# A change to a kernel

A Trainium2 kernel in Tile. Each change is traced through the code before it is run; then its result is given, and at the end why.

## The inputs

From the reference program:

~~~python
D_MODEL = 2048
BATCH = 1
SEQ = 512
DEPTH = 1
DEC_BATCH = 1
DEC_SEQ = 64
PAST_LEN = 1024
CHUNK = 64
MIX_WIDTH = D_MODEL
GLA_WIDTH = MIX_WIDTH // 2
GLA_HEADS = 4
GLA_DV = GLA_WIDTH // GLA_HEADS
GLA_DK = GLA_DV // 2
GLA_GATE_RANK = 16
GLA_GATE_NORM = 16.0
GDN_WIDTH = MIX_WIDTH - GLA_WIDTH
GDN_HEADS = 8
GDN_DV = GDN_WIDTH // GDN_HEADS
GDN_DK = 128
GDN_CONV = 4
GDN_CONV_DIM = 2 * GDN_HEADS * GDN_DK + GDN_WIDTH
D_FF = 5632
FFN_CONV = 3
N_MOD = 6
EPS = 1e-6
IN_SIZES = (GLA_HEADS * GLA_DK, GLA_HEADS * GLA_DK, GLA_WIDTH, GLA_WIDTH, GLA_GATE_RANK,
            GDN_HEADS * GDN_DK, GDN_HEADS * GDN_DK, GDN_WIDTH, GDN_WIDTH, GDN_HEADS, GDN_HEADS)
D_IN = sum(IN_SIZES)
IN_OFFSETS = tuple(int(v) for v in np.cumsum(IN_SIZES)[:-1])
kernel_name = 'hymba_gla_gdn_convglu_adaln_stream'
~~~

The reference program's inputs, by name, type and shape:

~~~text
x_prompt: float32 [1, 512, 2048]
x_sample: float32 [1, 64, 2048]
c_prompt: float32 [1, 2048]
c_sample: float32 [1, 2048]
state_gla: float32 [1, 1, 4, 128, 256]
state_gdn: float32 [1, 1, 8, 128, 128]
state_gdn_conv: float32 [1, 1, 3, 3072]
state_ffn_conv: float32 [1, 1, 2, 5632]
w_ada: float32 [1, 2048, 12288]
b_ada: float32 [1, 12288]
norm1: float32 [1, 2048]
w_in: float32 [1, 2048, 7200]
gla_wg: float32 [1, 16, 512]
gla_bg: float32 [1, 512]
gla_norm: float32 [1, 256]
gdn_conv_w: float32 [1, 4, 3072]
gdn_a_log: float32 [1, 8]
gdn_dt_bias: float32 [1, 8]
gdn_norm: float32 [1, 128]
w_out: float32 [1, 2048, 2048]
norm2: float32 [1, 2048]
w_up: float32 [1, 2048, 11264]
ffn_conv_w: float32 [1, 3, 5632]
ffn_conv_b: float32 [1, 5632]
w_down: float32 [1, 5632, 2048]
final_norm: float32 [2048]
~~~

## The kernel

This version passes the check below. Parts that the changes do not touch are left out, as marked.

~~~python
from contextlib import ExitStack, nullcontext
import numpy as np
import concourse.bass as bass
import concourse.tile as tile
from concourse import mybir
F32 = mybir.dt.float32
F32R = mybir.dt.float32r
I32 = mybir.dt.int32
AF = mybir.ActivationFunctionType
ALU = mybir.AluOpType
PSUM = bass.MemoryType.PSUM
DRAM = bass.MemoryType.DRAM
P = 128
D = 2048
KD = 16
TP, TS = 512, 64
HP, HS, HT = 256, 32, 288
NFF = 44
EPS = 1e-6
HZ, ZS = 290, 258
X_AT = (1, 2, 3, 4, 5)
AHEAD, JOB_AHEAD = 80, 80
JOB_RATE, ADA_RATE = 1.0, 0.72
TICK_US, HOP_US, DMA_US, ISSUE_US = 0.795, 0.25, 2.6, 0.5
ADA_BACKLOG, ADA_CREDIT = 1.0, 200.0
OP_US = {"V": (0.12, 1 / 960.0), "A": (0.10, 1 / 960.0), "G": (0.45, 1 / 400.0)}
ADA_AHEAD = 3
LATE = 3
N_EARLY = 4
N_EXTRA = 24
N_HRAW = 9
N_RAW = 6
# ... lines 33 to 39 stand in the diff
B11, T1, T2, B21, T3, B22, T4 = range(7)
LEVELS = (1, 2, 4, 8, 16, 32, 64)
def _pair_mask(s):
    r = np.arange(P)
    same = (r[:, None] // (2 * s)) == (r[None, :] // (2 * s))
    m = same & ((r[:, None] // s) % 2 == 0)
    return m[:, (r // s) % 2 == 1].astype(np.float32)
def _shape_constants():
    r = np.arange(P)
    bd = (r[:, None] // 64) == (r[None, :] // 64)
# ... lines 50 to 76 left out
class Kern:
    def __init__(self, tc, ctx, i, o):
        self.tc, self.nc, self.ctx, self.i, self.o = tc, tc.nc, ctx, i, o
        self.n = 0
        self.cp = ctx.enter_context(tc.tile_pool(name="cp", bufs=1, side="left"))
# ... lines 82 to 96 left out
    def name(self, s):
        self.n += 1
        return f"{s}_{self.n}"
# ... lines 100 to 107 left out
    def junk(self):
        if not self.scrap:
            self.scrap.append(self.kp.tile([P, P], F32, name="scrap"))
# ... lines 111 to 113 left out
    def rsqrt(self, out, src, n, parts=P):
        self.tv.tensor_scalar_add(out[:parts, :n], src[:parts, :n], EPS)
        self.pool.tensor_tensor(out[:parts, :n], out[:parts, :n], self.mhalf[:parts, :n], op=ALU.pow)
# ... lines 117 to 129 left out
    def gdn(self, qF, kF, x, gain, hcols, gb, s0, s_out, o_put, last_level):
# ... lines 131 to 139 left out
        for b in range(4):
            A.activation(dl[:, b], gb[:, b], AF.Relu, bias=ngcol[:, b:b + 1])
            A.activation(du[:, b], gb[:, b], AF.Relu, bias=gcol[:, b:b + 1], scale=-1.0)
        A.activation(dl, dl, AF.Exp, scale=-1.0)
        A.activation(du, du, AF.Exp, scale=-1.0)
# ... lines 145 to 154 left out
        for b in range(4):
            A.activation(junk, kps[:, b], AF.Square, accum_out=ss[:, b:b + 1])
            A.activation(kT[:, b], kps[:, b], AF.Copy, scale=wk[:, b:b + 1])
        yield from self.until()
        yield from self.rsqrt_steps(kt[:, 0], ss, 4)
        V.tensor_tensor(kt[:, 1], kt[:, 0], kt[:, 0], op=ALU.mult)
        V.tensor_tensor(kt[:, 0], kt[:, 0], beta, op=ALU.mult)
        V.tensor_tensor(kt[:, 2], kt[:, 1], nbe, op=ALU.mult)
        V.tensor_tensor(kt[:, 1], kt[:, 1], nbeta, op=ALU.mult)
        yield from self.until()
        for b in range(4):
            A.activation(dl[:, b], dl[:, b], AF.Copy, scale=kt[:, 1, b:b + 1])
# ... lines 167 to 181 left out
        V.tensor_tensor(a, ps, dl, op=ALU.mult)
# ... lines 183 to 186 left out
        V.tensor_tensor(du, ps, du, op=ALU.mult)
        V.tensor_tensor(qF, qF, gb, op=ALU.mult)
# ... lines 189 to 195 left out
        for s in (16, 32):
# ... lines 197 to 201 left out
            V.tensor_tensor(pm.rearrange("p (b n) -> p b n", b=4), ps[:, :256].rearrange("p (b n) -> p b n", b=4),
                            mask4(c[f"p{s}"]), op=ALU.mult)
# ... lines 204 to 207 left out
            V.tensor_tensor(uh, uh, row4(ps[:, :256], s), op=ALU.add)
            yield from self.hop()
            if s < last_level:
                A.activation(half(t, s, 0), half(self.transpose4(u), s, 0), AF.Copy)
# ... lines 212 to 226 left out
        for b in range(4):
            A.activation(vb[:, b], vps[:, b], AF.Copy, scale=kt[:, 0, b:b + 1])
# ... lines 229 to 231 left out
        for b in range(4):
            parts = [(0, P, st)] if not pair else [(0, 64, s0[2 * b]), (64, P, s0[2 * b + 1])]
            if parts[0][2] is not None:
                ps, r = self.bank(), self.half()
                for lo, hi, s_ in parts:
                    T.matmul(ps[lo:hi, :P], kF[:, b, lo:hi], s_, start=True, stop=True)
                V.scalar_tensor_tensor(r, ps[:, :P], kt[:, 2, b:b + 1], vb[:, b], op0=ALU.mult, op1=ALU.add)
# ... lines 239 to 245 left out
            A.activation(w, ps[:, :P], AF.Copy)
            yield from self.hop()
            for n, (lo, hi, s_) in enumerate(parts):
# ... lines 249 to 253 left out
                else:
                    e = self.g_egs[:, 2 * b + n:2 * b + n + 1] if pair else egl[:, b:b + 1]
                    V.scalar_tensor_tensor(sn, s_, e, ps[:, :P], op0=ALU.mult, op1=ALU.add)
# ... lines 257 to 260 left out
            if parts[0][2] is None:
                T.matmul(ps[:, :P], du[:, b], w, start=True, stop=True)
            else:
                T.matmul(ps[:, :P], du[:, b], w, start=True, stop=False)
                for lo, hi, s_ in parts:
                    T.matmul(ps[lo:hi, :P], qF[:, b, lo:hi], s_, start=False, stop=True)
            A.activation(ops[:, b], ps[:, :P], AF.Copy, scale=rq[:, b:b + 1])
# ... lines 268 to 272 left out
        for b in range(4):
            A.activation(junk, ops[:, b], AF.Square, scale=float(P) ** -0.5, accum_out=ss[:, b:b + 1])
        yield from self.until()
        yield from self.rsqrt_steps(rr, ss, 4)
        for b in range(4):
            A.activation(ops[:, b], ops[:, b], AF.Copy, scale=rr[:, b:b + 1])
        yield from self.hop()
        fps = self.transpose4(ops)
        A.activation(kF, fps, AF.Copy, scale=gain)
        yield from self.until()
        yield from self.wait_for(x, "gate")
        V.tensor_tensor(kF, kF, x["gate"](), op=ALU.mult)
        yield from self.hop()
        o_put(kF)
    def charge(self, key, n, extra=0.0):
        base, per = OP_US[key]
        start = max(self.free[key], self.now + HOP_US, self.chain or 0.0)
        self.free[key] = end = start + base + per * n + extra
        if self.chain is not None:
            self.chain = end
# ... lines 293 to 300 left out
    def wait_for(self, x, name):
        while name not in x or self.now < x[name, "at"]:
# ... lines 303 to 305 left out
    def timed(self, f, *a):
        old, self.chain = self.chain, self.now
        r = f(*a)
        end, self.chain = self.chain + HOP_US, old
        return r, end
# ... lines 311 to 314 left out
    def until(self):
        while self.now < self.chain + HOP_US:
# ... lines 317 to 322 left out
    def inverse16(self, a, work):
# ... lines 324 to 339 left out
        for i in range(1, 15):
            rest = slice(i + 1, 16)
            sh = [32, 15 - i, i]
            G.tensor_tensor(xt[:, rest, :i], xx[:, rest, i:i + 1].to_broadcast(sh), xx[:, i:i + 1, :i].to_broadcast(sh), op=ALU.mult)
            G.tensor_tensor(xx[:, rest, :i], xx[:, rest, :i], xt[:, rest, :i], op=ALU.add)
# ... lines 345 to 357 left out
        for w, x in enumerate((t, u)):
            self.tv.tensor_tensor(x.rearrange("p b (n j) -> p b n j", n=8), cm[:, w].unsqueeze(2).to_broadcast(sh),
                                    c["bd16"].rearrange("p (n j) -> p n j", n=8).unsqueeze(1).to_broadcast(sh), op=ALU.mult)
        yield from self.hop()
        return u, t
    def gla(self, nb, qF, kF, g, x, s0, s_out, o_put):
# ... lines 364 to 374 left out
        V.tensor_tensor(at, ps, self.bc4(c["ident"], nb), op=ALU.mult)
        yield
        for s in LEVELS:
            if pair and s == 64:
                continue
# ... lines 380 to 384 left out
            V.tensor_tensor(ev[:, :, 0], ref, gv[:, :, 0], op=ALU.subtract)
            V.tensor_tensor(ev[:, :, 1], gv[:, :, 1], ref, op=ALU.subtract)
            A.activation(e, e, AF.Exp, scale=1.0 / 16.0)
# ... lines 388 to 391 left out
            V.tensor_tensor(qc.rearrange("p (n s) -> p n s", s=s), qv[:, :, 1], ev[:, :, 1], op=ALU.mult)
            kv = kF.rearrange("p b t -> p (b t)").rearrange("p (n h s) -> p n h s", h=2, s=s)
            V.tensor_tensor(ev[:, :, 0], kv[:, :, 0], ev[:, :, 0], op=ALU.mult)
# ... lines 395 to 404 left out
        A.activation(qd, g, AF.Exp, scale=1.0 / 16.0)
        yield from self.until()
        V.tensor_tensor(qd, qd, qF, op=ALU.mult)
# ... lines 408 to 411 left out
        V.tensor_tensor(kd.rearrange("p (n s) -> p n s", s=seg),
                        gs[:, :, seg - 1:seg].to_broadcast([P, nseg, seg]), gs, op=ALU.subtract)
        yield from self.until()
        A.activation(kd, kd, AF.Exp, scale=1.0 / 16.0)
        yield from self.until()
        kd3 = kd.rearrange("p (b t) -> p b t", b=nb)
        V.tensor_tensor(kd3, kd3, kF, op=ALU.mult)
        egl = self.small(4)
        A.activation(egl[:, :nseg].unsqueeze(2), gs[:, :, seg - 1:seg], AF.Exp, scale=1.0 / 16.0)
        kT = self.m()[:, :w].rearrange("p (b t) -> p b t", b=nb)
        yield from self.hop()
        A.activation(kT, self.transpose4(kd3, nb), AF.Copy)
# ... lines 424 to 427 left out
        ons = [self.m()[:, :512].rearrange("p (b t) -> p b t", b=2) for _ in range(nb // 2)]
        st = None
        for b in range(nb):
            if b % 2 == 0:
                ops = self.bank().rearrange("p (b t) -> p b t", b=2)
            parts = [(0, P, st)] if not pair else [(0, 64, s0[2 * b]), (64, P, s0[2 * b + 1])]
            first = parts[0][2] is None
            T.matmul(ops[:, b % 2], at[:, b], vT[b], start=True, stop=first)
            if not first:
                for lo, hi, s_ in parts:
                    T.matmul(ops[lo:hi, b % 2], qd[:, b, lo:hi], s_, start=False, stop=True)
            for n, (lo, hi, s_) in enumerate(parts):
# ... lines 440 to 444 left out
                else:
                    sc = 2 * b + n if pair else b
                    V.scalar_tensor_tensor(sn, s_, egl[:, sc:sc + 1], ps[:, :256], op0=ALU.mult, op1=ALU.add)
# ... lines 448 to 451 left out
            A.activation(junk, ops[:, b % 2], AF.Square, scale=1.0 / 16.0, accum_out=ss[:, b:b + 1])
            if b % 2 == 1:
                yield from self.until()
                yield from self.rsqrt_steps(rr[:, b - 1:b + 1], ss[:, b - 1:b + 1], 2)
                V.tensor_tensor(ons[b // 2], ops, self.col4(rr[:, b - 1:b + 1], 256), op=ALU.mult)
# ... lines 457 to 459 left out
        for f in range(2):
# ... lines 461 to 463 left out
            A.activation((qd, kd3)[f], ps[:, :w].rearrange("p (b t) -> p b t", b=nb), AF.Copy, scale=self.vec("gla_norm", f))
            yield
        yield from self.until()
        for f in range(2):
            dst = (qd, kd3)[f]
            yield from self.wait_for(x, f"gate{f}")
            V.tensor_tensor(dst, dst, x[f"gate{f}"](), op=ALU.mult)
# ... lines 471 to 473 left out
    def later(self, at, f):
        self.due.append((at, f))
    def run_due(self):
        while self.due and self.due[0][0] <= self.now:
            self.due.pop(0)[1]()
    def fewer(self, n):
        while sum(j[0].__name__ == "gdn" for j in self.jobs) > n:
            yield WAIT
    def start(self, gen, at=0.0):
        self.jobs.append([gen, max(at, self.now)])
    def spawn(self, gen):
        self.tasks.append([gen, self.now])
        self.run_tasks(self.tasks[-1:])
    def run_tasks(self, tasks):
        for j in tasks:
            self.chain = j[1]
            done = next(j[0], self) is self
            j[1], self.chain = self.chain, None
            if done:
                self.tasks.remove(j)
    def tick(self):
# ... lines 495 to 498 left out
        while self.at_job >= 1:
# ... lines 500 to 502 left out
        while self.at_ada >= 1 and self.free["V"] - self.now < ADA_BACKLOG:
            r = next(self.ada, self)
# ... lines 505 to 507 left out
    def job_step(self):
        for j in list(self.jobs):
            self.chain = j[1]
            r = next(j[0], self)
# ... lines 512 to 516 left out
    def drain(self):
        while self.jobs or self.tasks:
# ... lines 519 to 522 left out
    def mm6(self, ps, wh, wl, act, start, stop, halves=((0, HT), (1, HT)), bank=None):
# ... lines 524 to 527 left out
                T.matmul(ps[:, h if bank is None else bank, :n], wh, x[:, h, :n], start=f, stop=False)
        for h, n in halves:
            T.matmul(ps[:, h if bank is None else bank, :n], wl, ah[:, h, :n], start=False, stop=stop)
    def gemm(self, ps, src, acts, order=None, tick=lambda: None):
        n, i = len(acts), 0
        for k0 in order or range(0, n, 8):
            k1 = min(n, k0 + 8)
            wh, wl = self.wtile(src(k0, k1))
            for k in range(k0, k1):
                self.mm6(ps, wh[:, k - k0], wl[:, k - k0], acts[k], i == 0, i == n - 1)
                tick()
# ... lines 539 to 553 stand in the diff
        return hh, hl
    def hslot(self, tag, shape):
        return self.hp.tile(shape, F32, tag=tag, name=self.name("hs"))
    def load_vectors(self):
        nc, i = self.nc, self.i
        rows = lambda a: a.rearrange("(n p) -> n p", p=P)
        rows2 = lambda a: a.rearrange("i (n p) -> i n p", p=P).rearrange("i n p -> (i n) p")
        groups = [
            [("c0", rows(i["c_prompt"][0]), 16), ("c1", rows(i["c_sample"][0]), 16)],
            [("b_ada", rows(i["b_ada"][0]), 96), ("norm1", rows(i["norm1"][0]), 16), ("norm2", rows(i["norm2"][0]), 16)],
# ... lines 564 to 595 left out
    def split(self, pool, src, tag, w, bufs, raw=None):
# ... lines 597 to 602 left out
        with self.tc.high_priority(offset=AHEAD):
            nc.sync.dma_start(raw[:, :n_].rearrange("p (k n) -> p k n", k=k), src)
            self.ta.activation(hi[:, :n_], raw[:, :n_], AF.Copy)
            self.tv.tensor_tensor(lo[:, :n_], raw[:, :n_], hi[:, :n_].bitcast(F32), op=ALU.subtract)
# ... lines 607 to 609 left out
    def head(self, pool):
        nc, i = self.nc, self.i
        V, A, T = nc.vector, nc.scalar, nc.tensor
        xT = pool.tile([P, KD, 2, HT], F32, tag="xT", bufs=1, name="xT")
        places = [f"h{c}{k}" for k in range(15, 4, -1) for c in "hl"]
# ... lines 615 to 617 left out
        def x_load(b):
            n = P if b < 4 else TS
            xt[b] = [slot() for _ in range(4)]
            for q in range(4):
                f = slice(q * 512, (q + 1) * 512)
                nc.sync.dma_start(xt[b][q][:n], i["x_prompt"][0, b * P:(b + 1) * P, f] if b < 4 else i["x_sample"][0, :, f])
        def x_square(b):
            n = P if b < 4 else TS
            ms[b] = pool.tile([P, 8], F32, tag="ms4", bufs=2, name=self.name("ms4"))
            for q in range(4):
                A.activation(junk[:n], xt[b][q][:n], AF.Square, scale=float(D) ** -0.5, accum_out=ms[b][:n, q:q + 1])
                squared.append(last())
        def x_norm(b):
            n, m = P if b < 4 else TS, ms[b]
            V.tensor_reduce(m[:n, 4:5], m[:n, 0:4], axis=mybir.AxisListType.X, op=ALU.add)
# ... lines 633 to 637 left out
        def x_turn(b, middle):
            n = P if b < 4 else TS
            per = 4 if b < 4 else 8
            for k0 in range(0, KD, per):
# ... lines 642 to 647 left out
                put = (lambda o, x: A.activation(o, x, AF.Copy)) if even else V.tensor_copy
                ahead = 4 * b + (8 if k0 // per < 2 else 10)
                with self.tc.issue_after(squared[min(len(squared), ahead) - 1]):
                    if b < 4:
                        put(xT[:, k0:k0 + per, b // 2, (b % 2) * P:(b % 2 + 1) * P], ps.rearrange("p (k t) -> p k t", k=per))
                    else:
                        for h in range(2):
                            put(xT[:, k0:k0 + per, h, HP:HT], ps.rearrange("p (k h t) -> p k h t", k=per, h=2)[:, :, h])
# ... lines 656 to 672 left out
        self.mod = self.cp.tile([P, 6, KD, 2], F32, name="mod")
        s1 = self.cp.tile([P, KD, 2], F32, name="s1")
        hraw = self.hraw = lambda: pool.tile([P, 1024], F32, tag="hraw", bufs=N_HRAW, name=self.name("hraw"))
        todo = [(g, mi, k0) for g in range(len(GROUPS)) for mi in (1, 0) for k0 in range(0, KD, 4)]
        got = {}
        per_tile = lambda g: 4 if GROUPS[g][1] == 2 else 2
        def ada_ahead(n):
            for j in range(len(got), min(n, len(todo))):
                g, mi, k0 = todo[j]
                (m0, nm), per = GROUPS[g], per_tile(g)
                c0, w = mi * D + m0 * P, nm * P
                got[j] = [hraw()[:, :per * w].rearrange("p (k n) -> p k n", k=per) for _ in range(4 // per)]
# ... lines 685 to 687 left out
        def ada_fill():
            while len(got) < len(todo):
# ... lines 690 to 696 left out
        def modulation(g):
            (m0, nm), per = GROUPS[g], per_tile(g)
            w = nm * P
            for n in range(8 * g, 8 * g + 8):
                _, mi, k0 = todo[n]
# ... lines 702 to 705 left out
                    with self.tc.issue_after(last) if k == 0 else nullcontext():
                        T.matmul(ps[32 * k:32 * k + 32, :w], cs[:, k0 + k], got[n][k // per][:, k % per], start=(k0 == 0), stop=(k0 == KD - 4))
                    last = nc.cur_bb.bb.instructions[-1]
                summed[:] = [last]
                got[n] = None
                ada_fill()
                if k0 + 4 < KD:
                    yield
                    continue
                rw = pool.tile([P, 512], F32, tag="rw", bufs=1, name=self.name("rw"))
# ... lines 716 to 721 stand in the diff
                self.put_mod(mi, m0, m, nm)
                if mi == 1:
                    self.scale_mod(s1, 1, "norm1", m0, nm)
        pairs = [(g, e) for g in range(len(GROUPS)) for e in range(0, len(EARLY), 2)]
        self.h, raws = [], {}
        def w_ahead(n):
# ... lines 728 to 733 stand in the diff
        x_load(4)
        ada_ahead(4)
        v_load(1)
        ada_ahead(7)
        w_ahead(1)
        nar = self.narrow_load(*GROUPS[0])
        x_square(0)
        x_norm(0)
        x_scale(0)
        x_square(1)
        for b in range(5):
            if b < 4:
                x_norm(b + 1)
            if b < 3:
                x_square(b + 2)
            x_turn(b, (lambda b=b: x_scale(b + 1)) if b < 4 else None)
            if b > 0:
# ... lines 751 to 756 stand in the diff
        late = [lambda g=g: v_turn(g) for g in range(2, 7)]
# ... lines 758 to 768 stand in the diff
            mods = iter(()) if end else modulation(g + 1)
            units = nm * len(EARLY)
            done = stepped = 0
            def product(e, j, k):
# ... lines 773 to 781 stand in the diff
                if e == 0:
                    for k in ks:
                        if k == len(self.h):
                            make(k)
                        self.mm_narrow(k, nar[:, k - m0])
                        for j in range(2):
                            product(e, j, k)
                        if k == ks[1]:
                            w_ahead(3 * g + 3)
                    if end:
                        raw = self.xr()
                        self.ps_nar = raw[:, :2 * HT].rearrange("p (h t) -> p h t", h=2)
                        V.tensor_copy(self.ps_nar[:64], ps_nar[:64, :, :HT])
                    for j in range(2):
                        self.sum_early(j, g, ps[j], accs[j])
                    continue
                for j in range(2):
                    if e == 4 and not end and j == 0:
                        nar = self.narrow_split(pool, self.narrow_load(*GROUPS[g + 1]))
                    for k in ks:
                        if e == 4 and not end and j == 1 and k - m0 < 2:
                            make(len(self.h))
                        product(e, j, k)
                        if g == 0 and e == 4:
                            v_load(2 + 2 * j + k)
                        if g == 1 and e == 2 and late:
                            late.pop(0)()
                        if k == ks[1] and j == 0:
                            w_ahead(3 * g + e // 2 + 3)
                    self.sum_early(e + j, g, ps[j], accs[e + j])
            if g == 0:
                v_load(6)
            for _ in mods:
                pass
    def pair_load(self, offs, k0, n):
        raw, w = self.raw(), n * P
        for e, off in enumerate(offs):
            self.nc.sync.dma_start(raw[:, e * w:(e + 1) * w].rearrange("p (k n) -> p k n", k=n), self.w_in(off)(k0, k0 + n))
        return raw
    def pair_split(self, raw, n):
        nc, w = self.nc, n * P
        hi, lo = [self.wq.tile([P, 1024], F32R, tag="w" + c, bufs=3, name=self.name("w" + c))[:, :2 * w] for c in "hl"]
        with self.tc.high_priority(offset=AHEAD):
            nc.scalar.activation(hi, raw[:, :2 * w], AF.Copy)
            nc.vector.tensor_tensor(lo, raw[:, :2 * w], hi.bitcast(F32), op=ALU.subtract)
        return [[x[:, e * w:(e + 1) * w].rearrange("p (k n) -> p k n", k=n) for x in (hi, lo)] for e in range(2)]
    def sum_early(self, e, g, ps, acc):
        nc = self.nc
        name, _, h = EARLY[e]
        sc = Q_SCALE if name == "aq" else 1.0
        if g == 0:
            nc.scalar.activation(acc, ps[:, :, :HT], AF.Copy, scale=sc)
            return
        out = acc
        if g == len(GROUPS) - 1 and name == "q":
            out = self.ps_q0 = self.xr()[:, :2 * HT].rearrange("p (h t) -> p h t", h=2)
        nc.vector.scalar_tensor_tensor(out, ps[:, :, :HT], sc, acc, op0=ALU.mult, op1=ALU.add)
        if g == len(GROUPS) - 1 and name != "q":
            nc.sync.dma_start(self.halves(self.early[name, h]), acc[:, :, :HP])
            nc.sync.dma_start(self.halves(self.sd[name][:, h * TS:(h + 1) * TS]), acc[:, :, HP:])
    def put_mod(self, mi, k0, m, n=4):
        self.nc.vector.tensor_tensor(
            self.mod[:, mi, k0:k0 + n], m,
            self.vec("b_ada", mi * KD + k0, n).unsqueeze(2).to_broadcast([P, n, 2]), op=ALU.add)
    def scale_mod(self, out, mi, norm, k0, n=4):
        self.nc.vector.scalar_tensor_tensor(
            out[:, k0:k0 + n], self.mod[:, mi, k0:k0 + n], 1.0,
            self.vec(norm, k0, n).unsqueeze(2).to_broadcast([P, n, 2]), op0=ALU.add, op1=ALU.mult)
# ... lines 850 to 854 left out
    def pause(self, at):
        while self.now < at:
            yield WAIT
    def ada_sum(self, blk, acc):
# ... lines 859 to 866 left out
        _, at = self.timed(self.ta.activation, rows, ps[:, :256], AF.Copy)
# ... lines 868 to 871 left out
    def ada_blocks(self, blocks, accs):
# ... lines 873 to 875 left out
        for n, (blk, k0) in enumerate(todo):
            while len(got) < min(len(todo), n + 1 + (1 if self.ending else ADA_AHEAD)):
                j = len(got)
                own = lambda: self.ap.tile([P, 1024], F32, tag="aw", bufs=2, name=self.name("aw"))
                got.append(self.ada_load(*todo[j], self.xr if j % 2 and not self.ending else own))
# ... lines 881 to 885 left out
            for k in range(2):
                for s in range(2):
# ... lines 888 to 890 left out
                    else:
                        V.scalar_tensor_tensor(acc[s], w[:, k], col, acc[s], op0=ALU.mult, op1=ALU.add)
# ... lines 893 to 905 left out
    def narrow_split(self, pool, src):
# ... lines 907 to 909 left out
        nc.scalar.activation(s[:, :, 0:32], r, AF.Copy)
        nc.vector.tensor_tensor(s[:, :, 32:64], r, s[:, :, 0:32].bitcast(F32), op=ALU.subtract)
        return s
    def mm_narrow(self, k, w):
        T = self.nc.tensor
        for n, x in enumerate(self.h[k]):
            for h in range(2):
                T.matmul(self.ps_nar[:NW, h, :HT], w, x[:, h], start=(k == 0 and n == 0), stop=(k == KD - 1 and n == 1))
    def narrow(self, pool):
# ... lines 919 to 921 left out
        V.tensor_copy(na[:, :TP].rearrange("p (h t) -> p h t", h=2), self.ps_nar[:64, :, :HP])
        V.tensor_copy(na[:, TP:].rearrange("p (h t) -> p h t", h=2), self.ps_nar[:64, :, HP:HT])
# ... lines 924 to 944 left out
        A.activation(beta, br, AF.Exp, scale=-1.0)
# ... lines 946 to 948 left out
        V.tensor_tensor(ar, ar, dt, op=ALU.add)
        A.activation(y, ar, AF.Abs)
        A.activation(y, y, AF.Exp, scale=-1.0)
# ... lines 952 to 954 left out
        V.tensor_scalar(w, w, -1.0, 1e-30, op0=ALU.add, op1=ALU.max)
        V.reciprocal(w, w)
        V.tensor_tensor(w, w, y, op=ALU.mult)
        V.tensor_tensor(ln, ln, w, op=ALU.mult)
        V.scalar_tensor_tensor(ln, ar, 0.0, ln, op0=ALU.max, op1=ALU.add)
        V.scalar_tensor_tensor(ln, ln, -1.0, al, op0=ALU.mult, op1=ALU.mult)
# ... lines 961 to 979 left out
        V.tensor_tensor(self.g_wk[:, :32], last[:, :32], cum[:, :32], op=ALU.subtract)
        V.tensor_tensor(self.g_wk[:64, 32:36], last[:64, 36:40], cum[:64, 32:36], op=ALU.subtract)
        V.tensor_tensor(self.g_wk[64:, 32:36], last[64:, 32:36], cum[64:, 32:36], op=ALU.subtract)
        A.activation(self.g_wk, self.g_wk, AF.Exp)
        A.activation(self.g_nbe, cum, AF.Exp)
        V.scalar_tensor_tensor(self.g_nbe, self.g_nbe, -1.0, beta, op0=ALU.mult, op1=ALU.mult)
# ... lines 986 to 1006 left out
    def gdn_conv(self, ps, t, dst, name, h, done):
# ... lines 1008 to 1010 left out
        A.activation(cb[:, 3:515].rearrange("p (h t) -> p h t", h=2), ps[:, :, :HP], AF.Copy)
        V.tensor_copy(cb[:, 518:582].rearrange("p (h t) -> p h t", h=2), ps[:, :, HP:HT])
        V.tensor_copy(cb[:, 515:518], self.vmap["st_conv"].rearrange("p (i t) -> p t i", i=3)[:, t])
        A.activation(acc[:, :579], cb[:, 0:579], AF.Copy, scale=self.vec("gdn_conv_w", t))
        yield from self.until()
        for j in range(1, 4):
            V.scalar_tensor_tensor(acc[:, :579], cb[:, j:j + 579], self.vec("gdn_conv_w", 24 * j + t), acc[:, :579],
                                   op0=ALU.mult, op1=ALU.add)
        end = self.chain
        V.tensor_copy(self.cs[:, :, :, t], cb[:, 512:646].rearrange("p (s c) -> p s c", s=2)[:, :, 0:3])
        self.chain = end
        yield from self.until()
        A.activation(dst, acc[:, 0:512], AF.Silu)
        end = self.chain
        self.put_s(name, h, lambda s: A.activation(s, acc[:, 515:579], AF.Silu))
        done(end + HOP_US)
    def put_o(self, k, t):
        self.nc.sync.dma_start(self.od[k][:, :, :HP], t.rearrange("p b t -> p (b t)").rearrange("p (h t) -> p h t", h=2))
    def put_os(self, ks, t):
        for n, k in enumerate(ks):
            self.nc.sync.dma_start(self.od[k][:, :, HP:HT], t[:, n].rearrange("p (h t) -> p h t", h=2))
    def halves(self, ap):
        return ap.rearrange("p (h t) -> p h t", h=2)
    def gdn_heads(self):
# ... lines 1035 to 1042 left out
        def qk(h):
# ... lines 1044 to 1049 left out
            self.start(self.gdn(q, k, x, self.vec("gdn_norm", 0), slice(4 * h, 4 * h + 4),
# ... lines 1051 to 1053 left out
        def vg(h, x):
# ... lines 1055 to 1057 left out
            _, at = self.timed(A.activation, self.halves(gt), ps[:, :, :HP], AF.Silu)
            self.put_s("g", h, lambda t: A.activation(self.halves(t), ps[:, :, HP:HT], AF.Silu))
# ... lines 1060 to 1063 left out
        for h in range(8):
            if h < 7:
                xs.append(qk(h + 1))
# ... lines 1067 to 1074 left out
    def gdn_samples(self):
# ... lines 1076 to 1084 left out
        yield from self.gdn(q, k, x,
                          self.vec("gdn_norm", 0), slice(32, 36), self.decays(self.gd[32:36]), _States(self, "state_gdn", P),
# ... lines 1087 to 1104 left out
    def gla_gate(self, h, g, done):
# ... lines 1106 to 1108 left out
        parts = ((g, y, 0, TP, P), (gss, ys, TP, TS, TS))
        pss = [self.bank() for _ in parts]
        for ps, (z, t, c0, n, seg) in zip(pss, parts):
            T.matmul(ps[:, :n], self.wg[:, h * P:(h + 1) * P], self.na[:, c0:c0 + n], start=True, stop=True)
        for ps, (z, t, c0, n, seg) in zip(pss, parts):
            V.tensor_scalar_add(z, ps[:, :n], self.vec("gla_bg", h))
        yield from self.until()
        for z, t, c0, n, seg in parts:
            A.activation(t, z, AF.Abs)
        for z, t, c0, n, seg in parts:
            A.activation(t, t, AF.Exp, scale=-1.0)
        for z, t, c0, n, seg in parts:
            A.activation(t, t, AF.Ln, bias=one[:, 0:1])
        self.slower("A", 2.6)
        yield from self.until()
        for z, t, c0, n, seg in parts:
            V.scalar_tensor_tensor(t, z, 0.0, t, op0=ALU.min, op1=ALU.subtract)
            scan = lambda out, b: V.tensor_tensor_scan(out, one[:, :seg], t[:, b:b + seg], 0.0, op0=ALU.mult, op1=ALU.add)
# ... lines 1127 to 1131 left out
        done(self.chain + HOP_US)
    def gla_heads(self):
# ... lines 1134 to 1136 left out
        for h in range(4):
            self.ending = h == 3
            qk, x = [], {}
            for name, off, sc in (("aq", OFF_AQ, Q_SCALE), ("ak", OFF_AK, 1.0)):
                if (name, h) in self.early:
                    t = self.m("qkv")
                    self.nc.sync.dma_start(t, self.early[name, h])
                    qk.append(b4(t))
                    continue
                ps = self.in_tile(off + h * P)
                t = self.m("qkv")
                A.activation(self.halves(t), ps[:, :, :HP], AF.Copy, scale=sc)
                self.put_s(name, h, lambda t: A.activation(self.halves(t), ps[:, :, HP:HT], AF.Copy, scale=sc))
                qk.append(b4(t))
# ... lines 1151 to 1157 left out
            vT = [self.m().rearrange("p (b t) -> p b t", b=2) for _ in range(2)]
            for f in range(2):
                ps = self.in_tile(OFF_AV + h * 256 + f * P)
                t = self.m("qkv")
                _, at = self.timed(A.activation, self.halves(t), ps[:, :, :HP], AF.Copy)
                self.put_s(f"av{f}", h, lambda t: A.activation(self.halves(t), ps[:, :, HP:HT], AF.Copy))
                def turn(t=t, f=f, vT=vT, x=x, h=h):
                    tp = self.transpose4(b4(t))
                    for b in range(2):
                        _, at = self.timed(A.activation, vT[b][:, :, f * P:(f + 1) * P], tp[:, 2 * b:2 * b + 2], AF.Copy)
# ... lines 1168 to 1172 left out
            for f in range(2):
                ps = self.in_tile(OFF_AR + h * 256 + f * P, (8, 0) if h == 3 and f == 1 else None)
                gt = self.m("gt")
                _, at = self.timed(A.activation, self.halves(gt), ps[:, :, :HP], AF.Silu)
                self.put_s(f"ar{f}", h, lambda t: A.activation(self.halves(t), ps[:, :, HP:HT], AF.Silu))
# ... lines 1178 to 1180 left out
    def residual(self, ps, x1, gain):
        for c, z, q in ((slice(0, HP), slice(0, HP), 0), (slice(HP, HT), slice(ZS, HZ), 1)):
            self.tv.scalar_tensor_tensor(x1[:, :, z], ps[:, :, c], gain[:, q:q + 1], x1[:, :, z],
                                                op0=ALU.mult, op1=ALU.add)
    def load_o(self, k, place):
        nc = self.nc
        raw = (self.xr, self.raw)[k % 2]()
        r = raw[:, :2 * HT].rearrange("p (h t) -> p h t", h=2)
        nc.sync.dma_start(r, self.od[k])
        hh, hl = place()
        nc.scalar.activation(hh, r, AF.Copy)
        nc.vector.tensor_tensor(hl, r, hh.bitcast(F32), op=ALU.subtract)
        return hh, hl
# ... lines 1194 to 1196 left out
    def x_tile(self, m):
# ... lines 1198 to 1200 left out
        n = slice(m * P, (m + 1) * P)
        nc.sync.dma_start(raw[:, :512].rearrange("p (b t) -> p b t", b=4), i["x_prompt"][0, :, n].rearrange("(b p) n -> p b n", p=P))
        nc.sync.dma_start(raw[:TS, 512:512 + P], i["x_sample"][0, :, n])
        nc.gpsimd.memset(t[:, :, HP:ZS], 0.0)
        ps = self.transpose4(raw[:, :512].rearrange("p (b t) -> p b t", b=4))
        nc.scalar.activation(t[:, :, :HP], ps.rearrange("p (h b) t -> p h (b t)", h=2), AF.Copy)
        ps = self.bank()
        nc.tensor.transpose(ps[:, :TS], raw[:TS, 512:512 + P], self.c["ident"][:TS, :TS])
        nc.scalar.activation(t[:, :, ZS:], self.halves(ps[:, :TS]), AF.Copy)
        return t
    def x_place(self, m):
        return self.hp, f"h{'hl'[m % 2]}{m // 2}"
# ... lines 1213 to 1220 left out
    def norm_tile(self, m, first):
        nc = self.nc
        A, x = nc.scalar, self.x1[m]
        if first:
            A.activation(self.sq, x, AF.Square)
        else:
            t = self.xr()[:, :2 * HZ].rearrange("p (h t) -> p h t", h=2)
            A.activation(t, x, AF.Square)
            nc.vector.tensor_tensor(self.sq, self.sq, t, op=ALU.add)
        nc.sync.dma_start(self.xd[m], x)
        for c, q in ((slice(0, HP), 0), (slice(ZS, HZ), 1)):
            A.activation(x[:, :, c], x[:, :, c], AF.Copy, scale=self.s2[:, m, q:q + 1])
        nc.gpsimd.tensor_copy(x[:, 0, HP:ZS], self.mod[:, 3, m])
    def parts(self, j):
# ... lines 1235 to 1241 left out
    def split_z(self, hi, lo, src):
        self.nc.scalar.activation(hi, src, AF.Copy)
        self.nc.vector.tensor_tensor(lo, src, hi.bitcast(F32), op=ALU.subtract)
    def pair_early(self, j):
        V = self.nc.vector
        b11, b12, b21, b22 = self.parts(j)
        self.put(B11, j, b11)
        V.tensor_tensor(b11, b12, b11, op=ALU.subtract)
        self.put(T1, j, b11)
        t = self.xr()[:, :HZ]
        V.tensor_tensor(t, b22, b12, op=ALU.subtract)
        V.tensor_tensor(b12, b22, b11, op=ALU.subtract)
# ... lines 1254 to 1256 left out
        V.tensor_tensor(b21, b21, b12, op=ALU.subtract)
# ... lines 1258 to 1260 left out
    def pair_begin(self, j):
        V = self.nc.vector
        b11, b12, b21, b22 = self.parts(j)
        self.put(B11, j, b11)
        V.tensor_tensor(b11, b12, b11, op=ALU.subtract)
        V.tensor_tensor(b12, b22, b12, op=ALU.subtract)
    def pair_late(self, c, j):
        V = self.nc.vector
        t1, t3, b21, b22 = self.parts(j)
        if c == T2:
# ... lines 1271 to 1273 left out
            V.tensor_tensor(t2, b22, t1, op=ALU.subtract)
# ... lines 1275 to 1277 left out
        elif c == B21:
            self.put(B21, j, b21)
            V.tensor_tensor(self.t2s[j], b21, self.t2s[j], op=ALU.subtract)
# ... lines 1281 to 1288 left out
    def norm_end(self):
# ... lines 1290 to 1297 left out
        V.tensor_scalar(rs[:w, :5], ps[:w, :5], 1.0 / D, EPS, op0=ALU.mult, op1=ALU.add)
        nc.gpsimd.tensor_tensor(rs[:w, :5], rs[:w, :5], self.mhalf[:w, :5], op=ALU.pow)
        dg = self.ub.tile([P, 5, w], F32, tag="ca", name=self.name("dg"))
        V.tensor_tensor(dg[:w], self.c["ident"][:w, :w].unsqueeze(1).to_broadcast([w, 5, w]),
                        rs[:w, :5].unsqueeze(2).to_broadcast([w, 5, w]), op=ALU.mult)
        rb = self.rb = self.sq
        dv = dg.rearrange("p b t -> p (b t)")
        for h in range(2):
            ps = self.bank()
            T.matmul(ps[:, :HZ], self.c["ones"][:w], dv[:w, h * HZ:(h + 1) * HZ], start=True, stop=True)
            A.activation(rb[:, h], ps[:, :HZ], AF.Copy)
        nc.gpsimd.memset(rb[:, :, HP:ZS], 1.0)
# ... lines 1310 to 1317 left out
    def up_split(self, src):
        hi, lo = [self.wq.tile([P, 1024], F32R, tag="w" + c, bufs=3, name=self.name("w" + c))
                  .rearrange("p (k n) -> p k n", k=NPAIR) for c in "hl"]
        self.nc.scalar.activation(hi, src, AF.Copy)
        self.nc.vector.tensor_tensor(lo, src, hi.bitcast(F32), op=ALU.subtract)
# ... lines 1323 to 1326 left out
    def up_first(self, t):
        s1 = self.a[t, "s1"] = self.up_s(1)
        self.nc.vector.tensor_tensor(s1, self.a[t, "a21"], self.a[t, "a22"], op=ALU.add)
    def up_prep(self, t, c):
# ... lines 1331 to 1336 left out
        elif c == 1:
            w = self.up_split(g("s1"))
            s2 = a[t, "s2"] = self.up_s(2)
            with self.tc.issue_after(self.split_of):
                V.tensor_tensor(s2, g("s1"), g("a11"), op=ALU.subtract)
# ... lines 1342 to 1347 left out
        elif c == 4:
            V.tensor_tensor(g("a21"), g("a11"), g("a21"), op=ALU.subtract)
# ... lines 1350 to 1352 left out
        elif c == 5:
            V.tensor_tensor(g("s2"), g("a12"), g("s2"), op=ALU.subtract)
# ... lines 1355 to 1358 left out
    def up_product(self, t, c):
        if c == 0:
            self.banks = [self.bank()[:, :HZ] for _ in range(3)]
        T, (wh, wl) = self.nc.tensor, self.a.pop((t, "w", c))
        ps = self.banks[(0, 2, 1, 0, 1, 2, 1)[c]]
        for j in range(NPAIR):
            hi, lo, _ = self.combos[c, j]
# ... lines 1366 to 1368 left out
    def up_out(self, t, c):
# ... lines 1370 to 1372 left out
        tmp = lambda n: self.ub.tile([P, HZ], F32, tag=n, name=self.name(n))
        if c == 0:
            self.p1 = tmp("p1")
            A.activation(self.p1, x, AF.Copy)
        elif c == 1:
            self.r = tmp("r")
            V.tensor_tensor(self.r, z, self.p1, op=ALU.add)
        elif c == 2:
            self.g = self.ub.tile([P, 2, HZ], F32, tag="g", name=self.name("g"))
            V.tensor_tensor(self.g[:, 1], y, self.p1, op=ALU.add)
        elif c == 3:
            V.tensor_tensor(self.g[:, 0], x, self.rb[:, 0], op=ALU.mult)
        elif c == 4:
            self.v = self.v_tile()
            V.tensor_tensor(self.v[:, 1], y, self.r, op=ALU.add)
        elif c == 5:
            V.tensor_tensor(self.g[:, 1], z, self.g[:, 1], op=ALU.add)
            V.tensor_tensor(self.g[:, 1], self.g[:, 1], self.rb[:, 1], op=ALU.mult)
            self.up_gate(t, self.g)
        else:
            v = self.v
            V.tensor_tensor(v[:, 0], y, self.p1, op=ALU.add)
            V.tensor_tensor(v, v, self.rb, op=ALU.mult)
    def up_gate(self, t, g):
        A, G, fs, cb = self.nc.scalar, self.nc.gpsimd, self.fs, self.cb
        A.activation(self.halves(cb[:, 2:514]), g[:, :, :HP], AF.Identity, bias=g[:, 0, HP:HP + 1])
        A.activation(self.halves(cb[:, 516:580]), g[:, :, ZS:], AF.Identity, bias=g[:, 0, HP + 1:ZS])
        self.ca = self.ub.tile([P, 2 * HZ], F32, tag="ca", name=self.name("ca"))
        A.activation(self.ca[:, :578], cb[:, :578], AF.Copy, scale=self.vec("ffn_conv_w", t))
# ... lines 1402 to 1405 left out
    def up_conv(self, t, ca):
        V, A, cb = self.nc.vector, self.nc.scalar, self.cb
        for j, w in ((1, self.vec("ffn_conv_w", NFF + t)), (2, self.vec("ffn_conv_w2", t))):
            V.scalar_tensor_tensor(ca[:, :578], cb[:, j:j + 578], w, ca[:, :578], op0=ALU.mult, op1=ALU.add)
# ... lines 1410 to 1446 left out
    def acts(self, g):
        nc, out = self.nc, []
        places = self.sets[g % 2]
        for n in range(4):
            raw, hh, hl = [self.slot(places[3 * n + i], (F32, F32R, F32R)[i], HT) for i in range(3)]
# ... lines 1452 to 1483 left out
    def final(self, acts, free):
# ... lines 1485 to 1489 left out
        late = []
# ... lines 1491 to 1566 left out
def layer_kernel(tc, i, o):
    nc = tc.nc
    with ExitStack() as ctx:
# ... lines 1570 to 1584 left out
        with ExitStack() as early:
# ... lines 1586 to 1620 left out
            own, late = z[:N_EXTRA - 16], z[N_EXTRA - 16:]
# ... lines 1622 to 1703 left out
    def tile(self, shape, dt, tag, name):
        return self.p.tile(shape, dt, tag=tag, bufs=self.BUFS[tag], name=name)
# ... lines 1706 to 1729 left out
~~~

## The check

Each version is built for the chip and then run in the instruction-level simulator with its race detector on. The run must end, and the outputs must be finite and agree with the reference within bounds. A version can fail by a data race, a semaphore race, a deadlock, NaN or inf, wrong values, a read of memory that it has not written, or a refusal by the build. The simulator fills memory that was never written with NaN and refuses most reads of bytes that still belong to an earlier tile. Tile gives a tile its slot at its first write; tiles of one tag take their slots in the order in which the code first writes them, while other ready work may be reordered; a deadlock over slots is found when the kernel is built.

## Change 1, to the kernel above

~~~diff
--- before.py
+++ after.py
@@ -33,7 +33,7 @@
 NW = 66
 OFF_AQ, OFF_AK, OFF_AV, OFF_AR, OFF_ALR = 0, 512, 1024, 2048, 3072
 OFF_BQ, OFF_BK, OFF_BV, OFF_BG, OFF_BB = 3088, 4112, 5136, 6160, 7184
-GROUPS = ((0, 2), (2, 3), (5, 4), (9, 4), (13, 3))
+GROUPS = ((0, 2), (2, 2), (4, 3), (7, 4), (11, 3), (14, 2))
 EARLY = (("q", OFF_BQ, 0), ("aq", OFF_AQ, 0), ("ak", OFF_AK, 0), ("aq", OFF_AQ, 1), ("ak", OFF_AK, 1), ("aq", OFF_AQ, 2))
 Q_SCALE = float(P) ** -0.5
 NPAIR = KD // 2
@@ -539,15 +539,21 @@
                 i += 1
     def pgt(self):
         return self.pg.tile([P, 2, 512], F32, tag="g", name=self.name("g"))
-    def split_mod(self, x, s, b, hh, hl, tmp, other=False):
+    def scale_x(self, x, s, tmp, other=False):
         nc = self.nc
         for c, q in ((slice(0, HP), 0), (slice(HP, HT), 1)):
             if other:
-                nc.scalar.activation(tmp[:, :, c], x[:, :, c], AF.Identity, bias=b[:, q:q + 1], scale=s[:, q:q + 1])
-                continue
-            nc.vector.tensor_scalar(tmp[:, :, c], x[:, :, c], s[:, q:q + 1], b[:, q:q + 1], op0=ALU.mult, op1=ALU.add)
-        nc.scalar.activation(hh, tmp, AF.Copy)
-        nc.vector.tensor_tensor(hl, tmp, hh.bitcast(F32), op=ALU.subtract)
+                nc.scalar.activation(tmp[:, :, c], x[:, :, c], AF.Copy, scale=s[:, q:q + 1])
+            else:
+                nc.vector.tensor_scalar_mul(tmp[:, :, c], x[:, :, c], s[:, q:q + 1])
+    def shift_x(self, b, hh, hl, tmp):
+        nc = self.nc
+        parts = ((slice(0, HP), 0), (slice(HP, HT), 1))
+        for c, q in parts:
+            nc.scalar.activation(hh[:, :, c], tmp[:, :, c], AF.Identity, bias=b[:, q:q + 1])
+        for c, q in parts:
+            nc.vector.scalar_tensor_tensor(hl[:, :, c], tmp[:, :, c], b[:, q:q + 1], hh[:, :, c].bitcast(F32),
+                                           op0=ALU.add, op1=ALU.subtract)
     def htiles(self, k, w=HT):
         hh = self.hp.tile([P, 2, w], F32R, tag=f"hh{k}", name=self.name("hh"))
         hl = self.hp.tile([P, 2, w], F32R, tag=f"hl{k}", name=self.name("hl"))
@@ -716,6 +722,7 @@
                 V.tensor_copy(rw[:, :w], ps[:, :w])
                 if g > 0:
                     yield
+                    yield
                 pc = self.transpose4(rw[:, :w].rearrange("p (b t) -> p b t", b=nm), nm)
                 m = pool.tile([P, 4, 2], F32, tag="msum", bufs=2, name=self.name("msum"))[:, :nm]
                 V.tensor_reduce(m, pc.rearrange("p b (j q) -> p b q j", j=4)[:, :, 0:2], axis=mybir.AxisListType.X, op=ALU.add)
@@ -728,6 +735,16 @@
             for j in range(len(raws), min(n, len(pairs))):
                 g, e = pairs[j]
                 raws[j] = self.pair_load([off + h * P for _, off, h in EARLY[e:e + 2]], *GROUPS[g]), GROUPS[g][1]
+        scaled = {}
+        def scale(k):
+            if k not in scaled:
+                tmp = scaled[k] = pool.tile([P, 2, HT], F32, tag="tmp", bufs=2, name=self.name("tmp"))
+                self.scale_x(xT[:, k], s1[:, k], tmp, k in (1, 3))
+        def make(k):
+            hh, hl = self.htiles(k)
+            scale(k)
+            self.shift_x(self.mod[:, 0, k], hh, hl, scaled[k])
+            self.h.append((hh, hl))
         first, summed = modulation(0), []
         ada_ahead(2)
         x_load(3)
@@ -751,6 +768,10 @@
                 next(first)
             if b == 3:
                 v_turn(1)
+        for _ in range(3):
+            next(first, None)
+        for k in range(2):
+            scale(k)
         for _ in first:
             pass
         nar = self.narrow_split(pool, nar)
@@ -758,11 +779,6 @@
         w_ahead(2)
         ps_nar = self.ps_nar = self.pm.tile([P, 2, 512], F32, tag="nar", bufs=1, name="ps_nar")
         accs = [pool.tile([P, 2, HT], F32, tag=f"acc{e}", bufs=1, name=f"acc{e}") for e in range(len(EARLY))]
-        def make(k):
-            hh, hl = self.htiles(k)
-            tmp = pool.tile([P, 2, HT], F32, tag="tmp", bufs=2, name=self.name("tmp"))
-            self.split_mod(xT[:, k], s1[:, k], self.mod[:, 0, k], hh, hl, tmp, k in (1, 3))
-            self.h.append((hh, hl))
         for g, (m0, nm) in enumerate(GROUPS):
             ks = range(m0, m0 + nm)
             end = g == len(GROUPS) - 1
@@ -773,9 +789,12 @@
                 nonlocal done, stepped
                 self.mm6(ps[j], w[j][0][:, k - m0], w[j][1][:, k - m0], self.h[k], k == m0, k == ks[-1])
                 done += 1
-                while stepped < 10 and stepped * (units - nm) < 10 * done:
+                while stepped < 12 and (stepped - 2) * (units - nm - 2) < 10 * done:
                     next(mods, None)
                     stepped += 1
+                    if stepped == 7 and not end:
+                        for i in range(2):
+                            scale(m0 + nm + i)
             for e in range(0, len(EARLY), 2):
                 w = self.pair_split(*raws[3 * g + e // 2])
                 ps = [self.pgt() for _ in range(2)]
~~~

### Trace

1. The diff by hunk.
   - `GROUPS`: five groups become six. Sizes 2,3,4,4,3 become 2,2,3,4,3,2.
   - `split_mod` becomes `scale_x` (x·s into `tmp`) and `shift_x` (adds b into `hh`, residue into `hl`).
   - `modulation`: a second `yield` for g > 0 between the `rw` copy and `transpose4`.
   - New `scaled`, `scale(k)` and `make(k)`: pool tag "tmp", bufs=2; tags hh/hl.
   - Before the group loop: three `next(first, None)`, then `scale(0)`, `scale(1)`.
   - The old `make` is removed.
   - `product`: 12 steps, new rate, `scale` of two next-group tiles at `stepped == 7`.

2. Coverage of `GROUPS`. Starts 0,2,4,7,11,14 plus sizes 2,2,3,4,3,2 give ends 2,4,7,11,14,16 = KD. There is no gap and no overlap. Raw widths: `per_tile` is 4 for nm=2 (4·256 = 1024) and 2 otherwise (768 or 1024), inside `hraw` [P, 1024]. `pair_load` takes 2·nm·128 ≤ 1024. `pairs` grows from 15 to 18 entries and `raws[3 * g + e // 2]` reaches 17. These indices hold.

3. Operands of the new pair. `scale_x` uses a ScalarE Copy with a [P,1] scale, or a VectorE scalar multiply, on SBUF tiles. `shift_x` uses Identity with a [P,1] bias, which the Trainium skill's ScalarE page gives as `func(scale * in + bias)`. The VectorE form then computes (tmp + b) − hh with one [P,1] scalar and two SBUF tensors, both full-height. All are legal, and hl is the residue of the same sum, so the split still represents x·s + b up to rounding.

4. Is `s1` written before `scale(0)`? For g=0 the todo order is `mi` 1 (k0 = 0,4,8,12), then `mi` 0. Calls 1 to 3 stop at the yields for k0 = 0,4,8. Call 4 finishes k0 = 12, runs `put_mod` and `scale_mod(s1, 1, "norm1", ...)`, and goes on to the first `mi` 0 block. The b loop makes four calls (b = 1..4); three more follow, the seventh ending the generator, which the default `None` absorbs. `s1` for k = 0,1 is written before `scale`, and `mod[:, 0]` before `make`.

5. Is `s1` written before `scale` inside `product`? For g > 0: calls 1,2,3 end at k0 = 0,4,8; call 4 copies `rw` and yields; call 5 only takes the second yield; call 6 transposes, writes `s1` and issues the next block's matmuls; calls 7 and 8 go on; call 9 copies `rw`, 10 yields, and 11 writes `mod[:, 0]` and ends. At `stepped == 7` seven calls are done, so `s1` is written one call earlier. That closes.

6. Can two `tmp` slots deadlock? `scale` of two next-group tiles holds both slots until `make` at e = 4, j = 1. A current-group `make(k)` written after that point would need a third slot too early. Step 7 is taken when 4·(units − nm − 2) < 10·done.
   - nm=2: units − 4 = 8, 32 < 10·done, so done = 4.
   - nm=3: 18 − 5 = 13, 52 < 10·done, so done = 6.
   - nm=4: 24 − 6 = 18, 72 < 10·done, so done = 8.
   
   Each is exactly 2·nm, the last product of e = 0, after every `make(k)` of the current group. A tile's third-or-later `make` within e = 0 takes a slot whose earlier tile has had its `shift_x` written already. No cycle arises here.

7. Is `mod[:, 0]` ready at `make(len(self.h))`, e = 4, j = 1? Call 11 needs 8·(units − nm − 2) < 10·done. For nm=2, 64 < 10·done gives done = 7; for nm=3, 104 gives 11; for nm=4, 144 gives 15. Done at that place is 5·nm = 10, 15, 20. All reach call 11 first. With `end`, `mods` is an empty iterator and the scale branch is guarded by `not end`.

8. What else in the group loop counts trips by nm? `v_load(2 + 2 * j + k)` runs at g = 0, e = 4, with ks = 0,1 and j = 0,1: loads 2,3,4,5. Then `if g == 0: v_load(6)`. Group 0 is unchanged, so all vector groups are still loaded.

9. Next, `late = [lambda g=g: v_turn(g) for g in range(2, 7)]`: five entries, for vector groups 2,3,4,5,6. They are taken only by `if g == 1 and e == 2 and late: late.pop(0)()`, inside `for j in range(2)` and `for k in ks`. At e == 2 only this pass runs for g = 1. Before the change group 1 was (2, 3): 2·3 = 6 visits, five pops, the sixth stopped by `and late`. Now group 1 is (2, 2): j=0,k=2 pops v_turn(2); j=0,k=3 pops v_turn(3); j=1,k=2 pops v_turn(4); j=1,k=3 pops v_turn(5). Four visits, four pops.

10. Is v_turn(6) called anywhere else? `late` is local to `head`, and with the diff's hunks the code from its definition to the end of `head` is printed: `v_load(6)`, `for _ in mods: pass`, then `def pair_load`. No other pop and no drain of `late` stands there; g = 2..5 fail `g == 1`. The earlier printed call is `v_turn(1)`, a different index. So v_turn(6) is never issued, while its DMA load is.

11. What does that leave unwritten? The bodies of `v_turn` and the group table from line 564 on are left out, so the names in group 6 are not shown. The passing code loads and turns seven groups, 0 to 6, to provide the vectors that `self.vec(...)` and `self.vmap[...]` return, for instance `gdn_norm`, `gla_norm`, `gla_bg` and `ffn_conv_w`. The later phases read such vectors as bias or scale columns. Those of group 6 have no writer now, on every schedule: their first reader finds bytes that nothing has written. A failure of the lookup at build is the lesser alternative, if the map entry is made inside `v_turn`.

12. Weighing. The slot schedule and the step rate come out exact, and the scale/shift split is legal and numerically the same. The shortened group 1 drops the fifth deferred vector turn, a certain fault independent of scheduling. The forecast is a read of memory never written, where a vector of group 6 is first used; NaN further on would be its consequence.

Verdict before the run: it reads memory that it has not written, or goes out of bounds (chance of passing: 5 in 100).

### Result

The version read memory that it had not written, or went out of bounds.

~~~text
RuntimeError: Attempt to read data for sbuf tensor cols_195 (id: 19) accessed memory that's uninitialized
~~~

## Trying a fix

Steps 9 to 11 found this: group 1 now gives four pops for five entries of `late`, so `v_turn(6)` is never issued. The unwritten `cols_195` is likely its column tile. A repair must issue the fifth turn within the same pass, after `v_load(6)`.

~~~diff
--- before.py
+++ after.py
@@ -824,6 +824,8 @@
                         if g == 0 and e == 4:
                             v_load(2 + 2 * j + k)
-                        if g == 1 and e == 2 and late:
+                        while g == 1 and e == 2 and late:
                             late.pop(0)()
+                            if (j, k) != (1, ks[-1]):
+                                break
                         if k == ks[1] and j == 0:
                             w_ahead(3 * g + e // 2 + 3)
~~~

The first three visits still pop one entry each, and the visit at j = 1, k = 3 pops `v_turn(5)` and `v_turn(6)`, so all five run in their old order, before any work of e = 4. The new risk is two turns in a row, which may lean on bank or slot counts in left-out lines, or a second fault hidden so far in the new tile order. Steps 4 to 7 hold for the printed code, so a pass is likely. Chance of passing: 82 in 100.

The patched version passed the check.

The run confirms that the dropped turn was the fault and that no second one shows; the patched version was not run on a chip. The patch adds only `v_turn(6)` and the read no longer fails, so the missing bytes of `cols_195` were that turn's to write; its body is left out, so this is inferred from the run. The patch cures the fault and gives up only the spacing of two turns. "Must issue the fifth turn within the same pass" is too strong: the pass at `e == 4` of group 1 also follows `v_load(6)`. That place is untried.

## Why change 1 failed

A list of deferred work that is drained only by the visits of a loop, one entry a visit, needs at least as many visits as entries, and the visits here number 2·nm of group 1. In the passing kernel 2·3 = 6 visits covered five pops, with `and late` stopping the sixth.

A chip would likely be harmed too (not run): by the code, nothing issues the turn, so a reader would take whatever bytes lie there as vector values. The NaN fill and the refusal belong to the simulator.

The trace in hindsight. The forecast was right. Steps 9 and 10 decided it, and the patched version, which adds nothing but the missing pop, bears them out.

Step 6 holds. Step 7 of the stepping is taken inside the `product` of the last k at j = 1 of e = 0, which follows the last `make` of the group. A third or fourth `make` within e = 0 occurs only for g > 0, where the first two tiles were made during the group before. In group 0 both tiles are made in e = 0, from `tmp` tiles scaled before the loop.

Step 11 leans on left-out lines for what group 6 contains and which read fails; the result settles that a read fails in the simulator, not a lookup at build.

To carry over. When a change alters the trip counts of a loop that also drains a fixed list of deferred work, count the pops against the list's length, and check whether anything drains the remainder.
